# A change to a kernel

A Trainium2 kernel in Tile. Each change is traced through the code before it is run; then its result is given, and at the end why.

## The inputs

From the reference program:

~~~python
D_MODEL = 1024
BATCH = 1
SEQ = 512
DEPTH = 1
GRID_W = 64
D_MIX = 256
N_BRANCH = 4
EPS = 1e-6
HY_ORDER = 2
HY_SHORT = 3
HY_BANDS = 16
HY_EMB = 2 * HY_BANDS + 1
HY_FFN = 64
HY_TARGET = 1e-2
HY_FAST_DECAY = 0.3
HY_SLOW_DECAY = 1.5
FN_GROUPS = 4
MLA_HEADS = 4
MLA_NOPE = 64
MLA_ROPE = 32
MLA_V = 64
MLA_Q_RANK = 256
MLA_KV_RANK = 128
ROPE_THETA = 10000.0
Q_BLOCK = 128
NA_HEADS = 4
NA_HEAD_DIM = D_MIX // NA_HEADS
NA_WIN_R = 8
NA_WIN_C = 16
N_EXPERTS = 16
EC_CAPACITY_FACTOR = 2
D_FF_EXPERT = 1024
PLE_DIM = 256
HY_COLS = 3 * D_MIX
FN_COLS = D_MIX
NA_COLS = 3 * D_MIX
GATE_COLS = N_BRANCH * D_MODEL
IN_SIZES = (HY_COLS, FN_COLS, MLA_Q_RANK, MLA_KV_RANK, MLA_ROPE, NA_COLS, GATE_COLS)
IN_COLS = sum(IN_SIZES)
kernel_name = "hybrid_hyena_fnet_mla_natten_ec_moe_encoder"
~~~

The reference program's inputs, by name, type and shape:

~~~text
x: float32 [1, 512, 1024]
p: float32 [1, 1, 512, 256]
norm1_g: float32 [1, 1024]
w_in: float32 [1, 1024, 6304]
b_gate: float32 [1, 4096]
hy_conv_w: float32 [1, 3, 768]
hy_conv_b: float32 [1, 768]
hf_w1: float32 [1, 33, 64]
hf_b1: float32 [1, 64]
hf_freq: float32 [1, 2, 64]
hf_w2: float32 [1, 64, 64]
hf_b2: float32 [1, 64]
hf_w3: float32 [1, 64, 1024]
hy_skip: float32 [1, 2, 256]
q_norm_g: float32 [1, 256]
w_uq: float32 [1, 256, 384]
kv_norm_g: float32 [1, 128]
w_ukv: float32 [1, 128, 512]
rpb: float32 [1, 4, 15, 31]
w_br: float32 [1, 4, 256, 1024]
w_out: float32 [1, 1024, 1024]
norm2_g: float32 [1, 1024]
w_router: float32 [1, 1024, 16]
w_e_gate: float32 [1, 16, 1024, 1024]
w_e_up: float32 [1, 16, 1024, 1024]
w_e_down: float32 [1, 16, 1024, 1024]
norm3_g: float32 [1, 1024]
w_ple_gate: float32 [1, 1024, 1024]
w_ple_proj: float32 [1, 256, 1024]
final_g: float32 [1024]
~~~

## The kernel

This version passes the check below. Parts that the changes do not touch are left out, as marked.

~~~python
import math
from contextlib import ExitStack, contextmanager
import numpy as np
import concourse.bass as bass
from concourse import mybir
F32 = mybir.dt.float32
F32R = mybir.dt.float32r
I32 = mybir.dt.int32
U32 = mybir.dt.uint32
AF = mybir.ActivationFunctionType
ALU = mybir.AluOpType
AX = mybir.AxisListType
PSUM = bass.MemoryType.PSUM
DRAM = bass.MemoryType.DRAM
D = 1024
T = 512
R, C = 8, 64
NE, CAP = 16, 64
EPS = 1e-6
NEG = -1.0e30
TWO_PI_1 = 6.28125
TWO_PI_2 = float(np.float32(2 * math.pi - 6.28125))
TWO_PI_3 = float(np.float32(2 * math.pi - 6.28125 - float(np.float32(2 * math.pi - 6.28125))))
MAGIC = 12582912.0
PI_CLAMP = 3.1415925
TP = np.arange(T)
NAT = (TP % R) * C + TP // R
PAR = np.array([r * C + 2 * c2 + par for par in range(2) for c2 in range(32) for r in range(8)])
NW = 18
BIG = 10
HEAP = 26
MB = 11
EP = 9
NP = 14
LP = 100
FN = (2, 4)
XW = (0, 3)
SQP = (0, 2)
LB, LS, LC = 100, 0, 100
JOBS = {0: [("b", LB, 1), ("b", LB, 2)], 1: [("s", LS, 0), ("b", LB, 3)], 2: [("c", LC, 0)], 3: [("s", LS, 1)], 4: [("c", LC, 1)], 5: [("s", LS, 2)], 6: [("c", LC, 2)], 7: [("s", LS, 3)], 8: [("c", LC, 3)], 9: [("s", LS, 4)], 10: [("c", LC, 4)], 11: [("s", LS, 5)], 12: [("c", LC, 5)], 13: [("s", LS, 6)], }
KS = 4
SOLO = (14, 15)
TPOOL = 1
NB0 = 1
SM = {}
def _smalls_layout():
    off = 0
    for name, n in (("g1", 8), ("bg", 32), ("cw0", 6), ("cw1", 6), ("cw2", 6), ("cb", 6), ("sk", 4), ("qg", 2),
                    ("kg", 1), ("g3", 8), ("g2", 8), ("fr0", 1), ("fr1", 1), ("fb1", 1), ("fb2", 1)):
        SM[name] = (off, n)
        off += n
    return off
NSM = _smalls_layout()
def shape_constants():
# ... lines 55 to 78 left out
    c["c_rope"] = np.stack([np.tile(co, (4, 1)), np.tile(si, (4, 1))], axis=1)
# ... lines 80 to 87 left out
    wb = win.copy()
    wb[0] = 0.0
# ... lines 90 to 98 left out
        masks.append(np.repeat(np.where(ok, 0.0, NEG), 8, axis=1))
# ... lines 100 to 102 left out
    c["c_nat"] = np.tile(NAT[None, :], (128, 1))
    return {k: np.ascontiguousarray(v, dtype=np.float32) for k, v in c.items()}
def layouts(inp):
# ... lines 106 to 136 left out
    def put(name, v):
        off, n = SM[name]
        v = np.asarray(v).reshape(n, -1).T
        sm[:v.shape[0], off:off + n] = v
# ... lines 141 to 150 left out
    put("fr0", a["hf_freq"][0, 0])
    put("fr1", a["hf_freq"][0, 1])
    put("fb1", a["hf_b1"][0])
    put("fb2", a["hf_b2"][0])
    o["sm"] = sm
    o["hf_w1"] = a["hf_w1"][0]
# ... lines 157 to 171 left out
def body(tc, nc, A, out, dbg=None, stop=None):
    with ExitStack() as ctx:
        _body(ctx, tc, nc, A, out, dbg or {}, stop)
def _body(ctx, tc, nc, A, out, dbg, stop):
    act, dve, pool, pe, sp = nc.scalar, nc.vector, nc.gpsimd, nc.tensor, nc.sync
    def tap(name, ap, idx=None):
        if name in dbg:
            sp.dma_start(dbg[name] if idx is None else dbg[name][idx], ap)
    p0 = ctx.enter_context(tc.tile_pool(name="p0", bufs=1))
    dram = ctx.enter_context(tc.tile_pool(name="dram", bufs=1, space=DRAM))
    psum = ctx.enter_context(tc.tile_pool(name="psum", bufs=1, space=PSUM))
    NBANK = {"mm": 2, "pj": 1, "y": 1, "b": 2, "t": 2}
    def ps(tag):
        return psum.tile([128, 512], F32, name=f"ps_{tag}", tag=tag, bufs=NBANK[tag])
    sm = p0.tile([128, NSM], F32, name="sm")
    act.dma_start(sm, A["sm"])
    ident = p0.tile([128, 128], F32, name="ident")
    ones = p0.tile([128, 1], F32, name="ones")
    dve.memset(ones, 1.0)
    rfil = p0.tile([128, 4], F32, name="rfil")
    tiny = ctx.enter_context(tc.tile_pool(name="tiny", bufs=1))
    rbs = p0.tile([128, 512], F32, name="rbs")
    def S(name, i=0):
        o, n = SM[name]
        return sm[:, o + i:o + i + 1]
    hbg = p0.tile([128, 32], F32, name="hbg")
    dve.tensor_scalar(hbg, sm[:, SM["bg"][0]:SM["bg"][0] + 32], 0.5, None, op0=ALU.mult)
    def small(n, tag, dt=F32, bufs=8):
        return tiny.tile([128, 16], dt, name=tag, tag=tag, bufs=bufs)[:, :n]
    def rows(ap, b):
        return bass.AP(tensor=ap.tensor, offset=ap.offset + b * 16 * D, ap=[[D, 16], [C * D, 8], [1, D]])
    def rstd(v, scale, out=None, tag="r"):
        n = v.shape[1]
        ve = small(n, tag + "v", bufs=2)
        dve.tensor_scalar(ve, v, scale, EPS, op0=ALU.mult, op1=ALU.add)
        i = small(n, tag + "i", I32, bufs=2)
        dve.tensor_scalar(i, ve.bitcast(I32), 1, None, op0=ALU.arith_shift_right)
        dve.tensor_scalar(i, i, -1.0, 1597463007.0, op0=ALU.mult, op1=ALU.add)
        y = i.bitcast(F32)
        t = small(n, tag + "t", bufs=2)
        for it in range(3):
            dve.tensor_mul(t, y, y)
            dve.scalar_tensor_tensor(t, t, -0.5, ve, op0=ALU.mult, op1=ALU.mult)
            if it == 2:
                y2 = out if out is not None else small(n, tag + "o", bufs=2)
            else:
                y2 = y
            dve.scalar_tensor_tensor(y2, t, 1.5, y, op0=ALU.add, op1=ALU.mult)
            y = y2
        return y
    def row_bcast(r, tag="b"):
        p = ps(tag)
        for b in range(4):
            pe.matmul(p[:, b * 128:(b + 1) * 128], r[:, b:b + 1].to_broadcast([128, 128]), ident,
                      start=True, stop=True)
        return p
    ring = ctx.enter_context(tc.tile_pool(name="ring", bufs=6))
    mpool = ctx.enter_context(tc.tile_pool(name="mp", bufs=1))
    def MT(name, dt=F32):
        return mpool.tile([128, 512], dt, name=name, tag="m", bufs=MB)
    def YT(name, dt=F32R):
        return mpool.tile([128, 512], dt, name=name, tag="y", bufs=8)
    ctxL = ctx.enter_context(ExitStack())
    ctxR = ctx.enter_context(ExitStack())
    hpool = ctxL.enter_context(tc.tile_pool(name="hT", bufs=1))
    wsp = ctxL.enter_context(tc.tile_pool(name="wsplit", bufs=2))
    gp = ctxL.enter_context(tc.tile_pool(name="gp", bufs=1))
    rb = ctxL.enter_context(tc.tile_pool(name="rb", bufs=4))
    ctxB = ctxR.enter_context(ExitStack())
    pin = ctxB.enter_context(tc.tile_pool(name="pin", bufs=8, side="right"))
    heap = ctxB.enter_context(tc.tile_pool(name="heap", bufs=HEAP, side="right"))
    def H(name, dt=F32):
        return heap.tile([128, 512], dt, name=name, tag="h")
    def PIN(name):
        return pin.tile([128, 512], F32, name=name, tag="p")
    def U_():
        return gp.tile([128, 528], F32, name="U", tag="U", bufs=2)
    wq = {}
    def wload(key, src):
        t = ring.tile([128, 1024], F32, name="w", tag="w")
        sp.dma_start(t, src)
        wq[key] = t
    def wsplit(key):
        raw = wq.pop(key)
        hi = wsp.tile([128, 1024], F32R, name="whi", tag="whi")
        act.copy(hi, raw)
        lo = wsp.tile([128, 1024], F32R, name="wlo", tag="wlo")
        dve.tensor_sub(lo, raw, hi.bitcast(F32))
        return hi, lo
    def split(name, v, alloc=H, eng=dve):
        n, w = v.shape
        hi = (YT if name == "ht" else alloc)(name + "h", F32R)[0:n, 0:w]
        lo = (YT if name == "P" else MT if name == "M" else alloc)(name + "l", F32R)[0:n, 0:w]
        act.copy(hi, v)
        eng.tensor_sub(lo, v, hi.bitcast(F32))
        return hi, lo
    def mms(p, w, ws, m, ms, start, stop):
        mm3(p, w[0][:, ws], w[1][:, ws], m[0][:, ms], m[1][:, ms], start, stop)
    act.dma_start(ident, A["c_id"])
    zt = H("zt")
    act.dma_start(zt[0:33], A["c_z"])
    w1 = H("w1")
    act.dma_start(w1[0:33, 0:64], A["hf_w1"])
    act.dma_start(w1[0:64, 64:128], A["hf_w2"])
    hhi = [hpool.tile([128, 512], F32R, name=f"hhi{k}") for k in range(8)]
    hlo = [hpool.tile([128, 512], F32R, name=f"hlo{k}") for k in range(8)]
    xt_ = []
    for i in range(4):
        t = ring.tile([128, 1024], F32, name="w", tag="w")
        sp.dma_start(t.rearrange("p (k t) -> p k t", k=2), A["xT"][:, 2 * i:2 * i + 2])
        if i in XW:
            wload(XW.index(i), A["w_in"][XW.index(i)])
        xt_.append(t)
    w01 = []
    for k in range(8):
        x = xt_[k // 2][:, (k % 2) * 512:(k % 2 + 1) * 512]
        act.activation(hhi[k], x, AF.Copy, scale=S("g1", k))
        dve.scalar_tensor_tensor(hlo[k], x, S("g1", k), hhi[k].bitcast(F32), op0=ALU.mult, op1=ALU.subtract)
        if k == 1:
            w01.append(wsplit(0))
    w01.append(wsplit(1))
    sq = None
    for k in range(8):
        x = xt_[k // 2][:, (k % 2) * 512:(k % 2 + 1) * 512]
        s2 = H("sq")
        if k in SQP:
            pool.tensor_mul(s2, x, x)
        else:
            act.activation(s2, x, AF.Square)
        if sq is None:
            sq = s2
        else:
            dve.tensor_add(sq, sq, s2)
    w3 = [H("w3a"), H("w3b")]
    for o in range(2):
        sp.dma_start(w3[o][0:64], A["hf_w3"][:, o * 512:(o + 1) * 512])
    win = []
    for i in range(4):
        t = YT("win", F32)
        sp.dma_start(t, A["c_win"][:, i])
        win.append(t)
    wload(2, A["w_in"][2])
    ht = []
    for i in range(4):
        t = H("ht")
        sp.dma_start(t, A["c_ht"][i])
        ht.append(t)
    for m in range(3, 6):
        wload(m, A["w_in"][m])
    p = ps("t")
    for b in range(4):
        pe.matmul(p[:, b:b + 1], sq[:, b * 128:(b + 1) * 128], ones, start=True, stop=True)
    act.copy(rbs, row_bcast(rstd(p[:, 0:4], 1.0 / D)))
    def sin_layer(p, fr, fb):
        a = H("sa")[0:64]
        dve.tensor_scalar(a, p, S(fb)[0:64], S(fr)[0:64], op0=ALU.add, op1=ALU.mult)
        k = H("sk")[0:64]
        dve.tensor_scalar(k, a, 1.0 / (2 * math.pi), MAGIC, op0=ALU.mult, op1=ALU.add)
        dve.tensor_scalar(k, k, MAGIC, None, op0=ALU.subtract)
        for c in (TWO_PI_1, TWO_PI_2, TWO_PI_3):
            dve.scalar_tensor_tensor(a, k, -c, a, op0=ALU.mult, op1=ALU.add)
        dve.tensor_scalar(a, a, PI_CLAMP, -PI_CLAMP, op0=ALU.min, op1=ALU.max)
        act.activation(a, a, AF.Sin)
        return a
    def mm3(p, whi, wlo, mhi, mlo, start, stop):
        pe.matmul(p, whi, mhi, start=start, stop=False)
        pe.matmul(p, whi, mlo, start=False, stop=False)
        pe.matmul(p, wlo, mhi, start=False, stop=stop)
    def proj(whi, wlo):
        p = ps("mm")
        for k in range(8):
            s = slice(k * 128, (k + 1) * 128)
            mm3(p, whi[:, s], wlo[:, s], hhi[k], hlo[k], k == 0, k == 7)
        return p
    def proj_in(m, dst, view=None):
        p = proj(*(w01[m] if m < 2 else wsplit(m)))
        if view is None:
            dve.tensor_mul(dst, p, rbs)
        else:
            dve.tensor_mul(view(dst), p.rearrange("p (c a r) -> p a c r", a=2, r=8),
                           rbs.rearrange("p (c a r) -> p a c r", a=2, r=8))
    UC = []
    for m in range(6):
        U = U_()
        dve.memset(U[:, 0:1], 0.0)
        dve.memset(U[:, 527:528], 0.0)
        proj_in(m, U[:, 8:520])
        dve.tensor_copy(U[:, 1:8], U[:, 512:519])
        dve.tensor_copy(U[:, 520:527], U[:, 9:16])
        t1 = H("c1")
        act.activation(t1, U[:, 8:520], AF.Identity, bias=S("cb", m), scale=S("cw1", m))
        dve.scalar_tensor_tensor(t1, U[:, 0:512], S("cw0", m), t1, op0=ALU.mult, op1=ALU.add)
        uc = H("uc")
        ov = uc.rearrange("p (a c r) -> p a c r", a=2, r=8)
        u2 = U[:, 16:528].rearrange("p (c a r) -> p a c r", a=2, r=8)
        t2 = t1.rearrange("p (c a r) -> p a c r", a=2, r=8)
        for par in range(2):
            dve.scalar_tensor_tensor(ov[:, par], u2[:, par], S("cw2", m), t2[:, par], op0=ALU.mult, op1=ALU.add)
        tap("uc", uc, m)
        UC.append(uc)
        if m == FN[0]:
            p = ps("b")
            pe.matmul(p[0:64], w1[0:33, 0:64], zt[0:33], start=True, stop=True)
            h1 = sin_layer(p[0:64], "fr0", "fb1")
        if m == FN[1]:
            p = ps("b")
            pe.matmul(p[0:64], w1[0:64, 64:128], h1, start=True, stop=True)
            h2 = sin_layer(p[0:64], "fr1", "fb2")
    ht = [split("ht", t) for t in ht]
    Pt, Mt = [], []
    prs = ps("t")
    for i in range(4):
        fb = []
        for o in range(2):
            p = ps("b")
            pe.matmul(p, h2[:, i * 128:(i + 1) * 128], w3[o][0:64], start=True, stop=True)
            f = H("fb")
            dve.tensor_mul(f, p, win[i])
            fb.append(f)
        P_, M_, Q_ = H("P"), H("M"), H("Q")
        for o in range(2):
            s = slice(o * 256, (o + 1) * 256)
            dve.tensor_add(P_[:, s], fb[o][:, 0:256], fb[o][:, 256:512])
            dve.tensor_sub(M_[:, s], fb[o][:, 0:256], fb[o][:, 256:512])
            act.activation(fb[o], fb[o], AF.Square)
            pool.tensor_add(Q_[:, s], fb[o][:, 0:256], fb[o][:, 256:512])
        Pt.append(split("P", P_, eng=dve))
        Mt.append(split("M", M_, eng=dve))
        for j in range(4):
            pe.matmul(prs[:, i * 4 + j:i * 4 + j + 1], Q_[:, j * 128:(j + 1) * 128], ones, start=True, stop=True)
    q4 = small(16, "q4", bufs=1)
    act.copy(q4, prs[:, 0:16])
    rq = small(4, "rq", bufs=1)
    dve.tensor_reduce(rq, q4.rearrange("p (i j) -> p j i", i=4), axis=AX.X, op=ALU.add)
    rstd(rq, 1.0, out=rfil)
    tap("rfil", rfil)
    KR, KI = [], []
    for fc in range(2):
        fs = slice(fc * 128, (fc + 1) * 128)
        fi = slice(256 + fc * 128, 256 + (fc + 1) * 128)
        for src, sl, dst in ((Pt, fs, KR), (Mt, fi, KI)):
            pr = []
            for par in (1, 0):
                p = ps("b")
                for j in range(2):
                    mms(p, ht[par * 2 + j], sl, src[par * 2 + j], slice(0, 512), j == 0, j == 1)
                if par:
                    od = H("od")
                    act.copy(od, p)
            kk = [MT("K0"), MT("K1")]
            dve.tensor_add(kk[0], p, od)
            dve.tensor_sub(kk[1], p, od)
            dst.append(kk)
    if stop == "filter":
        return
    hi_t = []
    for fc in range(2):
        r = []
        for tab in range(2):
            t = H("hi")
            sp.dma_start(t, A["c_hi"][fc, :, tab])
            r.append(t)
        hi_t.append(r)
    def long_conv(z, o):
        zt = []
        for par in range(2):
            p = ps("t")
            for j in range(2):
                for c in range(2):
                    pe.transpose(p[:, j * 256 + c * 128:j * 256 + (c + 1) * 128],
                                 z[c][:, par * 256 + j * 128:par * 256 + (j + 1) * 128], ident)
            zt.append(split("zt", p))
        Aq, Wq = [], []
        for fc in range(2):
            zz = []
            for tab in range(2):
                sl = slice(tab * 256 + fc * 128, tab * 256 + (fc + 1) * 128)
                p = ps("b")
                for par in range(2):
                    for j in range(2):
                        mms(p[:, par * 256:(par + 1) * 256], ht[par * 2 + j], sl, zt[par],
                            slice(j * 256, (j + 1) * 256), j == 0, j == 1)
                od = H("od")
                act.copy(od[:, 0:256], p[:, 256:512])
                q = H("ZZ")
                dve.tensor_add(q[:, 0:256], p[:, 0:256], od[:, 0:256])
                dve.tensor_sub(q[:, 256:512], p[:, 0:256], od[:, 0:256])
                zz.append(q)
            zr, zi = zz
            s = slice(o * 256, (o + 1) * 256)
            y, m1 = H("yy"), H("m1")
            for h in range(2):
                hs = slice(h * 256, (h + 1) * 256)
                kr, ki = KR[fc][h][:, s], KI[fc][h][:, s]
                dve.tensor_mul(y[:, hs], zr[:, hs], kr)
                dve.tensor_mul(m1[:, hs], zi[:, hs], ki)
                dve.tensor_mul(zr[:, hs], zr[:, hs], ki)
                dve.tensor_mul(zi[:, hs], zi[:, hs], kr)
            dve.tensor_sub(y, y, m1)
            dve.tensor_add(zr, zr, zi)
            a_, w_ = H("AA"), H("WW")
            for t, v in ((a_, y), (w_, zr)):
                dve.tensor_add(t[:, 0:256], v[:, 0:256], v[:, 256:512])
                dve.tensor_sub(t[:, 256:512], v[:, 0:256], v[:, 256:512])
            Aq.append(a_)
            Wq.append(w_)
        res = []
        for c in range(2):
            p = ps("b")
            for par in range(2):
                n = 0
                for fc in range(2):
                    for tab, src in ((0, Aq), (1, Wq)):
                        pe.matmul(p[:, par * 256:(par + 1) * 256],
                                  src[fc][:, par * 256 + c * 128:par * 256 + (c + 1) * 128],
                                  hi_t[fc][tab][:, par * 256:(par + 1) * 256], start=n == 0, stop=n == 3)
                        n += 1
            t = H("cv")
            act.activation(t, p, AF.Identity, bias=0.0, scale=rfil[:, o * 2 + c:o * 2 + c + 1])
            dve.scalar_tensor_tensor(t, z[c], S("sk", o * 2 + c), t, op0=ALU.mult, op1=ALU.add)
            res.append(t)
        return res
    Y = {}
    @contextmanager
    def later(n):
        c = tc.cur_priority
        tc.cur_priority = c + n
        yield
        if not n:
            return
        tc.cur_priority = c
    def put_y(n, c, t):
        if "y" in dbg:
            t2 = H("ytap")
            act.copy(t2, t)
            tap("y", t2, n * 2 + c)
        hi = YT("yh")
        act.copy(hi, t)
        lo = YT("yl")
        dve.tensor_sub(lo, t, hi.bitcast(F32))
        Y[n, c] = hi, lo
    z = UC[4:6]
    cv = long_conv(z, 0)
    z = []
    for c in range(2):
        t = H("z1")
        dve.tensor_mul(t, cv[c], UC[c])
        z.append(t)
    cv = long_conv(z, 1)
    for c in range(2):
        t = H("yt")
        dve.tensor_mul(t.rearrange("p (c a r) -> p a c r", a=2, r=8),
                       cv[c].rearrange("p (a c r) -> p a c r", a=2, r=8),
                       UC[2 + c].rearrange("p (a c r) -> p a c r", a=2, r=8))
        put_y(0, c, t)
    M = [MT(f"M{d}") for d in range(8)]
    first = [True] * 8
    def gates(n):
        wbr = []
        for d in range(8):
            wload(("g", n, d), A["w_in"][18 + n * 8 + d])
            t = rb.tile([128, 256], F32, name="wb", tag="wb")
            sp.dma_start(t, A["w_br"][n * 8 + d])
            wbr.append(t)
        for d in range(8):
            bh = rb.tile([128, 256], F32R, name="bh", tag="bh", bufs=2)
            act.copy(bh, wbr[d])
            bl = rb.tile([128, 256], F32R, name="bl", tag="bl", bufs=2)
            dve.tensor_sub(bl, wbr[d], bh.bitcast(F32))
            p = proj(*wsplit(("g", n, d)))
            g = gp.tile([128, 512], F32, name="sg", tag="sg", bufs=3)
            dve.tensor_mul(g, p, rbs)
            act.activation(g, g, AF.Tanh, bias=hbg[:, n * 8 + d:n * 8 + d + 1], scale=0.5)
            q = ps("pj")
            for c in range(2):
                s = slice(c * 128, (c + 1) * 128)
                mm3(q, bh[:, s], bl[:, s], Y[n, c][0], Y[n, c][1], c == 0, c == 1)
            if first[d]:
                dve.scalar_tensor_tensor(M[d], g, 1.0, q, op0=ALU.add, op1=ALU.mult)
                first[d] = False
            else:
                dve.scalar_tensor_tensor(g, g, 1.0, q, op0=ALU.add, op1=ALU.mult)
                dve.tensor_add(M[d], M[d], g)
    if stop == "hyena":
        return
    for m in range(12, 18):
        wload(m, A["w_in"][m])
    rpb = [H("rpb0"), H("rpb1")]
    for i in range(2):
        sp.dma_start(rpb[i].rearrange("p (h m) -> p h m", h=2), A["rpb"][:, 2 * i:2 * i + 2])
    mk = [H("mk0"), H("mk1")]
    sp.dma_start(mk[0][:, 0:448], A["c_mask"][:, 0:448])
    sp.dma_start(mk[1][:, 0:192], A["c_mask"][:, 448:640])
    BM = {}
    for typ, (m0, nk, mt, mo) in enumerate(((64, 192, 0, 0), (0, 256, 0, 192), (0, 192, 1, 0))):
        for pair in range(2):
            t = H("BM")
            for hh in range(2):
                pool.tensor_add(t[:, hh * nk:(hh + 1) * nk], rpb[pair][:, hh * 256 + m0:hh * 256 + m0 + nk],
                                mk[mt][:, mo:mo + nk])
            BM[typ, pair] = t
    na = []
    for i in range(6):
        t = PIN("na")
        proj_in(12 + i, t)
        na.append(t)
    vch = []
    p = ps("t")
    vt = H("vch")
    for c in range(2):
        pe.transpose(p[:, c * 128:(c + 1) * 128], na[4 + c][:, 0:128], ident)
        pe.transpose(p[:, 256 + c * 128:256 + (c + 1) * 128], na[4 + c][:, 384:512], ident)
    act.copy(vt[0:64, 0:256], p[0:64, 0:256])
    act.copy(vt[64:128, 0:256], p[64:128, 256:512])
    vch.append(vt[:, 0:256])
    for i in range(1, 4):
        p = ps("t")
        vt = H("vch")
        for c in range(2):
            pe.transpose(p[:, c * 128:(c + 1) * 128], na[4 + c][:, 128 * i - 64:128 * i + 64], ident)
        act.copy(vt[:, 0:256], p[:, 0:256])
        vch.append(vt[:, 0:256])
    KB = ((0, 24, 0), (8, 32, 1), (24, 32, 1), (40, 24, 2))
    PIECES = (((0, 64, 0, 0), (64, 192, 1, 0)), ((0, 128, 1, 0), (128, 256, 2, 0)),
              ((0, 128, 2, 0), (128, 256, 3, 0)), ((0, 128, 3, 0), (128, 192, 0, 64)))
    for pair in range(2):
        py = ps("y")
        for b in range(4):
            k0, nkc, typ = KB[b]
            nk = nkc * 8
            if b % 2 == 0:
                pb = [ps("b"), ps("b")]
                for bb in (b, b + 1):
                    kk0, kn = KB[bb][0] * 8, KB[bb][1] * 8
                    for hh in range(2):
                        hs = slice(hh * 64, (hh + 1) * 64)
                        pe.matmul(pb[hh][:, (bb % 2) * 256:(bb % 2) * 256 + kn],
                                  na[pair][hs, bb * 128:(bb + 1) * 128],
                                  na[2 + pair][hs, kk0:kk0 + kn], start=True, stop=True)
            s = H("s")
            sv = s[:, 0:2 * nk].rearrange("p (h k) -> p h k", h=2)
            for hh in range(2):
                dve.scalar_tensor_tensor(sv[:, hh], pb[hh][:, (b % 2) * 256:(b % 2) * 256 + nk], 0.125,
                                         BM[typ, pair][:, hh * nk:(hh + 1) * nk], op0=ALU.mult, op1=ALU.add)
            mx, nm, sm_, ri = small(2, "nmx", bufs=4), small(2, "nnm", bufs=4), small(2, "nsm", bufs=4), small(2, "nri", bufs=4)
            dve.reduce_max(mx, sv, axis=AX.X)
            dve.tensor_scalar(nm, mx, -1.0, None, op0=ALU.mult)
            for hh in range(2):
                act.activation(sv[:, hh], sv[:, hh], AF.Exp, bias=nm[:, hh:hh + 1], accum_out=sm_[:, hh:hh + 1])
            dve.reciprocal(ri, sm_)
            for hh in range(2):
                dve.tensor_scalar(sv[:, hh], sv[:, hh], ri[:, hh:hh + 1], None, op0=ALU.mult)
            pt = ps("t")
            PTt = H("PTn")
            for i, (a0, a1, vc, ro) in enumerate(PIECES[b]):
                n = a1 - a0
                for hh in range(2):
                    o = i * 256 + hh * 128
                    pe.transpose(pt[0:ro + n, o:o + 128], sv[:, hh, a0 - ro:a1], ident)
                act.copy(PTt[ro:ro + n, i * 256:(i + 1) * 256], pt[ro:ro + n, i * 256:(i + 1) * 256])
            for i, (a0, a1, vc, ro) in enumerate(PIECES[b]):
                n = a1 - a0
                for hh in range(2):
                    o = i * 256 + hh * 128
                    pe.matmul(py[hh * 64:(hh + 1) * 64, b * 128:(b + 1) * 128],
                              vch[vc][ro:ro + n, pair * 128 + hh * 64:pair * 128 + (hh + 1) * 64],
                              PTt[ro:ro + n, o:o + 128], start=i == 0, stop=i == 1)
        put_y(3, pair, py)
    gates(0)
    if stop == "na":
        return
    for m in range(8, 12):
        wload(m, A["w_in"][m])
    rope = []
    for i in range(2):
        t = H("rope")
        sp.dma_start(t, A["c_rope"][:, i])
        rope.append(t)
    wuq = []
    for k in range(2):
        t = H("wuq")
        sp.dma_start(t, A["w_uq"][:, k])
        wuq.append(split("wuq", t))
    wukv = H("wukv")
    sp.dma_start(wukv, A["w_ukv"])
    wukv = split("wukv", wukv)
    cs_, sq_ = [], []
    for i in range(3):
        t = PIN("cq")
        proj_in(8 + i, t)
        s = PIN("sq")
        act.activation(s, t, AF.Square)
        cs_.append(t)
        sq_.append(s)
    p = ps("t")
    for b in range(4):
        s = slice(b * 128, (b + 1) * 128)
        pe.matmul(p[:, b:b + 1], sq_[0][:, s], ones, start=True, stop=False)
        pe.matmul(p[:, b:b + 1], sq_[1][:, s], ones, start=False, stop=True)
        pe.matmul(p[:, 4 + b:5 + b], sq_[2][:, s], ones, start=True, stop=True)
    rq_ = rstd(p[:, 0:4], 1.0 / 256, tag="q")
    rk_ = rstd(p[:, 4:8], 1.0 / 128, tag="k")
    cn = []
    pq = row_bcast(rq_)
    for i in range(2):
        t = H("cn")
        dve.scalar_tensor_tensor(t, cs_[i], S("qg", i), pq, op0=ALU.mult, op1=ALU.mult)
        cn.append(split("cn", t))
    pk = row_bcast(rk_)
    t = H("cn")
    dve.scalar_tensor_tensor(t, cs_[2], S("kg"), pk, op0=ALU.mult, op1=ALU.mult)
    cn.append(split("cn", t))
    every = slice(0, 512)
    p = PIN("kpe")
    proj_in(11, p)
    kr1, kr2 = H("kr1"), H("kr2")
# ... lines 688 to 695 left out
    for m in range(4):
        p = ps("b")
        for k in range(2):
            mms(p, wuq[k], slice(m * 128, (m + 1) * 128), cn[k], every, k == 0, k == 1)
        if m < 2:
            act.copy(qT[2 * m][0:64], p[0:64])
# ... lines 702 to 709 left out
    for m in range(2):
        p = ps("b")
        mms(p, wukv, slice(m * 128, (m + 1) * 128), cn[2], every, True, True)
        act.copy(kT[2 * m][0:64], p[0:64])
        act.copy(kT[2 * m + 1][0:64], p[64:128])
    V = [H("V0"), H("V1")]
    for i in range(2):
        p = ps("b")
        for j in range(2):
            b = 2 * i + j
            mms(p[:, j * 256:(j + 1) * 256], cn[2], slice(b * 128, (b + 1) * 128), wukv, slice(256, 512), True, True)
        act.copy(V[i], p)
    sc = 96.0 ** -0.5
    for pair in range(2):
        PT = {}
        for hh in range(2):
            h = 2 * pair + hh
            q_, k_ = split("qT", qT[h][0:96], eng=dve), split("kT", kT[h][0:96], eng=dve)
            Pq = []
            for b in range(4):
                p = ps("b")
                mms(p, q_, slice(b * 128, (b + 1) * 128), k_, slice(0, 512), True, True)
                mx = small(1, "mmx", bufs=4)
                dve.reduce_max(mx, p, axis=AX.X)
# ... lines 734 to 762 left out
    for i in range(4):
        t = H("ft")
        sp.dma_start(t, A["c_ft"][i])
        ft.append(split("ft", t))
    c64 = H("c64")
    sp.dma_start(c64[:, 0:256], A["c_c64"])
# ... lines 769 to 773 left out
    uk = []
    for par in range(2):
        p = ps("t")
        for j in range(2):
            for c in range(2):
                pe.transpose(p[:, j * 256 + c * 128:j * 256 + (c + 1) * 128],
                             ut[c][:, par * 256 + j * 128:par * 256 + (j + 1) * 128], ident)
        uk.append(split("uk", p))
    for c in range(2):
        e = [H("eC"), H("eS")]
        for par in range(2):
            p = ps("b")
            for j in range(2):
                mms(p, uk[par], slice(j * 256 + c * 128, j * 256 + (c + 1) * 128), ft[par * 2 + j], slice(0, 512),
                    j == 0, j == 1)
            act.copy(e[0][:, par * 256:(par + 1) * 256], p[:, 0:256])
            act.copy(e[1][:, par * 256:(par + 1) * 256], p[:, 256:512])
        p = ps("b")
        pe.matmul(p, c64[:, 0:128], e[0], start=True, stop=False)
        pe.matmul(p, c64[:, 128:256], e[1], start=False, stop=True)
        xo = H("xo")
        act.copy(xo[:, 0:256], p[:, 256:512])
# ... lines 796 to 803 left out
    xr = ctx.enter_context(tc.tile_pool(name="xr", bufs=1, side="right", reuse_waits="tile"))
    X = [xr.tile([128, D], F32, name=f"X{b}") for b in range(4)]
    nat = xr.tile([128, T], F32, name="nat")
    ia = xr.tile([128, 32], F32, name="ia")
    iap = xr.tile([128, 8], F32, name="iap")
    ii = xr.tile([128, 16], I32, name="ii")
    wr = xr.tile([128, 8, 16], F32, name="wr")
    wo = ctxR.enter_context(tc.tile_pool(name="wo", bufs=8, side="right", reuse_waits="tile"))
    def load_out(half):
        r_ = []
        for kp in range(4):
            wload("o", A["w_out"][half * 4 + kp])
            raw = wq.pop("o")
            for kk in range(2):
                r = raw[:, kk * 512:(kk + 1) * 512]
                hi = wo.tile([128, 512], F32R, name="woh", tag="woh")
                act.copy(hi, r)
                lo = wo.tile([128, 512], F32R, name="wol", tag="wol")
# ... lines 822 to 832 left out
    xl = ctx.enter_context(tc.tile_pool(name="xl", bufs=1, reuse_waits="tile"))
    def XH(name, dt=F32):
        return xl.tile([128, 512], dt, name=name, tag="x", bufs=8)
    xT = [[XH("xT"), XH("xT")] for b in range(4)]
    xe = xl.tile([128, D], F32, name="xe")
    grow = xl.tile([128, D], F32, name="grow")
    same = xl.tile([128, 64], F32, name="same")
    one = xl.tile([128, 128], F32, name="one")
    e6 = [xl.tile([128, 64], F32, name=f"e6{i}") for i in range(2)]
    WG = [xl.tile([128, D], F32, name=f"WG{k}") for k in range(8)]
    zp = ctx.enter_context(tc.tile_pool(name="zp", bufs=5, reuse_waits="tile"))
    h2d = dram.tile([T, D], F32, name="h2d")
    ppd = dram.tile([T, D], F32, name="ppd")
    def ZT(name):
        return zp.tile([128, D], F32, name=name, tag="z")
    pT = ZT("pT")
    wpp = [ZT("wpp") for k in range(2)]
    def bcast_row(t, ap):
        act.dma_start(t, bass.AP(tensor=ap.tensor, offset=ap.offset, ap=[[0, 128], [1, D]]))
    MG = []
    for d in range(8):
        hi = YT(f"Mh{d}")
        act.activation(hi, M[d], AF.Copy, scale=0.5)
        lo = MT("Ml", F32R)
        dve.scalar_tensor_tensor(lo, M[d], 0.5, hi.bitcast(F32), op0=ALU.mult, op1=ALU.subtract)
# ... lines 858 to 868 left out
    lgw = [xl.tile([128, 64], F32, name=f"lgw{i}") for i in range(2)]
# ... lines 870 to 875 left out
    def sumsq(t, acc, junk):
        act.activation(junk, t, AF.Square, accum_out=acc)
    def half_row(ap, b, h):
        r = rows(ap, b)
        return bass.AP(tensor=r.tensor, offset=r.offset + h * 512, ap=[*r.ap[:-1], [1, 512]])
    def project(b):
        for h in range(2):
            q = ps(("pj", "y")[h])
            for k in range(2):
                pe.matmul(q, pT[:, k * 512 + b * 128:k * 512 + (b + 1) * 128],
                          wpp[k][:, h * 512:(h + 1) * 512], start=k == 0, stop=k == 1)
            st = MT("st")
            act.activation(st, q, AF.Copy, scale=0.5)
            sp.dma_start(half_row(ppd[:], b, h), st)
# ... lines 890 to 892 left out
            p = ps("mm")
# ... lines 894 to 933 left out
    big = ctx.enter_context(tc.tile_pool(name="big", bufs=BIG, side="right", reuse_waits="tile"))
# ... lines 935 to 960 left out
    pv = p[:, 0:32].rearrange("p (a e) -> p a e", a=2)
    pe.matmul(pv, one, tv[:, :, 1, :], start=True, stop=True)
    m = xe[:, 704:720]
    dve.tensor_tensor(m, tv[:, 1, 0], pv[:, 1], op=ALU.is_ge)
# ... lines 965 to 969 left out
    dve.tensor_copy(ii, ia[:, 0:16])
    for par in range(2):
        r = slice(par * 64, (par + 1) * 64)
        dve.tensor_copy(iap[r], ia[r, 0:16].rearrange("p (a b) -> p a b", b=2)[:, :, par])
    tap("ia", ia)
    for b in range(4):
        h2 = ZT("h2")
        dve.scalar_tensor_tensor(h2, X[b], r2[:, b:b + 1], grow, op0=ALU.mult, op1=ALU.mult)
        act.dma_start(rows(h2d[:], b), h2)
    Z = [ZT(f"Z{b}") for b in range(2)]
    dst = [small(1, f"dst{i}", bufs=1) for i in range(2)]
# ... lines 981 to 985 left out
    for k in range(8):
        sp.dma_start(WG[k], A["w_ple_gate"][k])
        act.activation(WG[k], WG[k], AF.Copy, scale=S("g3", k))
    def parts(hi, lo, v, eng=dve):
        act.copy(hi, v)
        eng.tensor_sub(lo, v, hi.bitcast(F32))
    def xparts(b):
        r_ = []
        for i in range(2):
            r_.append((MT("xTh", F32R), YT("xTl")))
            parts(*r_[i], xT[b][i], pool)
        return r_
    nsplit = 0
    def gsplit(k, h, eng=dve):
        nonlocal nsplit
        hi, lo = gh_[nsplit % 2], gl_[nsplit % 2]
        nsplit += 1
        parts(hi, lo, WG[k][:, h * 512:(h + 1) * 512], eng)
        return hi, lo
    def base(i):
        bp, h = divmod(i, 2)
        p = [ps("b"), ps("b")]
        for k in range(8):
            gh, gl = gsplit(k, h, pool)
            for j in range(2):
                hi, lo = xps[2 * bp + j][k // 4]
                t = slice((k % 4) * 128, (k % 4 + 1) * 128)
                mm3(p[j], hi[:, t], lo[:, t], gh, gl, k == 0, k == 7)
        for j in range(2):
            act.copy(Z[2 * bp + j][:, h * 512:(h + 1) * 512], p[j])
# ... lines 1016 to 1027 left out
    def wtile(src):
        nonlocal n_w
        n_w += 1
        if n_w % (BIG + 6) < 6:
            t = ring.tile([128, 1024], F32, name="w", tag="w")
        else:
            t = big.tile([128, 1024], F32, name="w2", tag="w2")
        if src is not None:
            sp.dma_start(t, src)
        return t
    ys = [MT("ys"), MT("ys")]
    sg = XH("sg")
# ... lines 1040 to 1042 left out
    def fetch(e):
        r = slice((e % 2) * 64, (e % 2 + 1) * 64)
        g = pool.indirect_dma_start(out=xe[r], out_offset=None, in_=h2d[:],
                                in_offset=bass.IndirectOffsetOnAxis(ap=ii[0:64, e:e + 1], axis=0))
        p = ps("t")
        for k in range(8):
            pe.transpose(p[:, k * 64:(k + 1) * 64], xe[r, k * 128:(k + 1) * 128], ident[r, r])
        act.copy(xts[e % 2].rearrange("p a b -> p (a b)"), p)
        return g
# ... lines 1052 to 1059 left out
        g, u = ps("mm"), ps("mm")
# ... lines 1061 to 1068 left out
    def paired(y, lt, w, k0=0, k1=8):
        for k in range(k0, k1):
            for h in range(2):
                pe.matmul(y[h * 64:(h + 1) * 64], lt[:, k % 4, k // 4, :], w[k][:, h * 512:(h + 1) * 512],
                          start=k == 0, stop=k == 7)
# ... lines 1074 to 1086 left out
    def scatter(s_, hi, lo, add):
        for b in range(4):
            for h in range(2):
                p = ps("b")
                t = s_[:, b * 128:(b + 1) * 128]
                pe.matmul(p, t, hi[h], start=True, stop=False)
                pe.matmul(p, t, lo[h], start=False, stop=True)
                s = slice(h * 512, (h + 1) * 512)
                dve.tensor_add(add[b][:, s], add[b][:, s], p)
# ... lines 1096 to 1108 left out
    def correct():
        sel, yTh, yTl = rowsT.pop(0)
        ch, cl = [[MT("ch", F32R) for h in range(2)] for i in range(2)]
        for h in range(2):
            c = ps("pj")
            for k in range(8):
                gh, gl = gsplit(k, h)
                t = slice((k % 4) * 128, (k % 4 + 1) * 128)
                mm3(c, yTh[k // 4][:, t], yTl[k // 4][:, t], gh, gl, k == 0, k == 7)
            parts(ch[h], cl[h], c)
        scatter(sel, ch, cl, Z)
    def embed():
        for b in range(4):
            for h in range(2):
                pool.dma_start(pp[b][h], half_row(ppd[:], b, h))
        for i in range(2):
            pool.indirect_dma_start(out=ppg[i], out_offset=None, in_=ppd[:].rearrange("t (h d) -> (t h) d", h=2),
                                    in_offset=bass.IndirectOffsetOnAxis(ap=dsti[i], axis=0))
        for i in range(2):
# ... lines 1128 to 1131 left out
        for i, e in enumerate(SOLO):
            v = p[:, i * 64:(i + 1) * 64]
            pe.matmul(v, ia[0:64, e:e + 1].to_broadcast([64, 128]), ident[0:64, 0:64], start=True, stop=True)
            dve.tensor_scalar(e6[i], v, iap[:, 6:7], None, op0=ALU.is_equal)
        dve.tensor_scalar(same, p[:, 64:128], ia[:, 14:15], None, op0=ALU.is_equal)
# ... lines 1137 to 1152 left out
    def spread_rows(m, y, t):
        q = ps("b")
        for h in range(2):
            pe.matmul(q[h * 64:(h + 1) * 64], m[h], y[h], start=True, stop=True)
        dve.tensor_add(t, t, q)
    def row_rstd(v, tag, junk):
        a = small(1, tag + "a", bufs=2)
        sumsq(v, a, junk)
        q = ps("t")
        pe.matmul(q[:, 0:1], one, a, start=True, stop=True)
        return rstd(q[:, 0:1], 1.0 / D, tag=tag)
    def finish_start(x_, xgT, junk):
        p = ps("t")
        for k in range(4):
            pe.transpose(p[:, k * 128:(k + 1) * 128], x_[:, k * 128:(k + 1) * 128], ident)
        act.copy(xgT, p)
        r = row_rstd(x_, "u", junk)
        dve.tensor_scalar(r, r, 0.5, None, op0=ALU.mult)
        return r
    def finish_gate(c, xgT, k0, k1):
        paired(c, xgT.rearrange("p (a b c) -> p a b c", a=4, b=2), WG, k0, k1)
    def finish_end(i, x_, c, r, zg, junk):
        act.activation(zg, c, AF.Tanh, scale=r)
        dve.scalar_tensor_tensor(zg, zg, 1.0, ppg[i], op0=ALU.add, op1=ALU.mult)
        dve.tensor_add(x_, x_, zg)
        r = row_rstd(x_, "w", junk)
        dve.scalar_tensor_tensor(x_, x_, r, fin, op0=ALU.mult, op1=ALU.mult)
    fetch(0)
    for e in range(NP):
# ... lines 1182 to 1186 left out
        down(e, wd)
        for job, n, a_ in JOBS.get(e, ()):
            with later(n):
                {"b": base, "s": spread, "c": lambda j: correct()}[job](a_)
        if e == EP:
            pp = [[YT("PP", F32) for i in range(2)] for b in range(2)] + [
# ... lines 1193 to 1222 left out
    c15 = ps("mm")
# ... lines 1224 to 1253 left out
    for i in range(2):
        pool.indirect_dma_start(out=out.rearrange("t (h d) -> (t h) d", h=2),
                                out_offset=bass.IndirectOffsetOnAxis(ap=dsti[i], axis=0), in_=xg[i], in_offset=None)
_OUT = "out_0_dram"
def kernel(**inputs):
# ... lines 1259 to 1263 left out
    for name, v in layouts(inputs).items():
        key = f"in_{name}_dram"
        arrays[key] = v
        aps[name] = nc.dram_tensor(key, v.shape, mybir.dt.from_np(v.dtype), kind="ExternalInput").ap()
    out = nc.dram_tensor(_OUT, (T, D), F32, kind="ExternalOutput").ap()
# ... lines 1269 to 1273 left out
~~~

## The check

Each version is built for the chip and then run in the instruction-level simulator with its race detector on. The run must end, and the outputs must be finite and agree with the reference within bounds. A version can fail by a data race, a semaphore race, a deadlock, NaN or inf, wrong values, a read of memory that it has not written, or a refusal by the build. The simulator fills memory that was never written with NaN and refuses most reads of bytes that still belong to an earlier tile. Tile gives a tile its slot at its first write; tiles of one tag take their slots in the order in which the code first writes them, while other ready work may be reordered; a deadlock over slots is found when the kernel is built.

## Change 1, to the kernel above

~~~diff
--- before.py
+++ after.py
@@ -376,7 +376,8 @@
         if m == FN[1]:
             p = ps("b")
             pe.matmul(p[0:64], w1[0:64, 64:128], h1, start=True, stop=True)
-            h2 = sin_layer(p[0:64], "fr1", "fb2")
+            h2 = split("h2", sin_layer(p[0:64], "fr1", "fb2"))
+            w3 = [split("w3", w3[o][0:64]) for o in range(2)]
     ht = [split("ht", t) for t in ht]
     Pt, Mt = [], []
     prs = ps("t")
@@ -384,7 +385,7 @@
         fb = []
         for o in range(2):
             p = ps("b")
-            pe.matmul(p, h2[:, i * 128:(i + 1) * 128], w3[o][0:64], start=True, stop=True)
+            mms(p, h2, slice(i * 128, (i + 1) * 128), w3[o], slice(0, 512), True, True)
             f = H("fb")
             dve.tensor_mul(f, p, win[i])
             fb.append(f)
@@ -395,8 +396,8 @@
             dve.tensor_sub(M_[:, s], fb[o][:, 0:256], fb[o][:, 256:512])
             act.activation(fb[o], fb[o], AF.Square)
             pool.tensor_add(Q_[:, s], fb[o][:, 0:256], fb[o][:, 256:512])
-        Pt.append(split("P", P_, eng=dve))
-        Mt.append(split("M", M_, eng=dve))
+        Pt.append(split("P", P_, eng=pool))
+        Mt.append(split("M", M_, eng=pool))
         for j in range(4):
             pe.matmul(prs[:, i * 4 + j:i * 4 + j + 1], Q_[:, j * 128:(j + 1) * 128], ones, start=True, stop=True)
     q4 = small(16, "q4", bufs=1)
@@ -430,7 +431,7 @@
         for tab in range(2):
             t = H("hi")
             sp.dma_start(t, A["c_hi"][fc, :, tab])
-            r.append(t)
+            r.append(split("hi", t, eng=pool))
         hi_t.append(r)
     def long_conv(z, o):
         zt = []
@@ -473,8 +474,8 @@
             for t, v in ((a_, y), (w_, zr)):
                 dve.tensor_add(t[:, 0:256], v[:, 0:256], v[:, 256:512])
                 dve.tensor_sub(t[:, 256:512], v[:, 0:256], v[:, 256:512])
-            Aq.append(a_)
-            Wq.append(w_)
+            Aq.append(split("A", a_, eng=dve))
+            Wq.append(split("W", w_, eng=dve))
         res = []
         for c in range(2):
             p = ps("b")
@@ -482,9 +483,9 @@
                 n = 0
                 for fc in range(2):
                     for tab, src in ((0, Aq), (1, Wq)):
-                        pe.matmul(p[:, par * 256:(par + 1) * 256],
-                                  src[fc][:, par * 256 + c * 128:par * 256 + (c + 1) * 128],
-                                  hi_t[fc][tab][:, par * 256:(par + 1) * 256], start=n == 0, stop=n == 3)
+                        mms(p[:, par * 256:(par + 1) * 256],
+                            src[fc], slice(par * 256 + c * 128, par * 256 + (c + 1) * 128),
+                            hi_t[fc][tab], slice(par * 256, (par + 1) * 256), n == 0, n == 3)
                         n += 1
             t = H("cv")
             act.activation(t, p, AF.Identity, bias=0.0, scale=rfil[:, o * 2 + c:o * 2 + c + 1])
~~~

### Trace

**Step 1. Hunks in order.**
- Hunk 1: `h2` becomes a pair from `split("h2", ...)`, and `w3` becomes two pairs from `split("w3", w3[o][0:64])`. These are six tiles of tag `h`, rows 0:64.
- Hunk 2: the filter matmul becomes `mms` over `h2` and `w3[o]`, PSUM tag `b`, shape [128,512].
- Hunk 3: the low parts of `P` and `M` are computed on `pool` instead of `dve`.
- Hunk 4: each of the four `hi` tables becomes a pair, both tag `h`, low part on `pool`.
- Hunk 5: `Aq` and `Wq` hold pairs from `split("A", ...)` and `split("W", ...)`, tag `h`.
- Hunk 6: the inverse matmul becomes `mms` with `n == 0` and `n == 3`.

**Step 2. Hunk 1, names and bytes.** `sin_layer` returns `H("sa")[0:64]`, so `n, w = 64, 512`. `split` writes `[0:64, 0:512]` of both parts: `act.copy(hi, v)`, then `tensor_sub(lo, v, hi.bitcast(F32))`. The comprehension reads the old `w3` before the name is rebound. Rows 0:64 of the old `w3` came from `sp.dma_start(w3[o][0:64], ...)`. Every byte read later is written first.

**Step 3. Hunk 2, the matmul.** `mms(p, h2, slice(i*128,(i+1)*128), w3[o], slice(0,512), True, True)` gives a stationary [64,128] and a moving [64,512], so the output is [128,512] fp32, one bank. `mm3` sets start on the first of three only and stop on the last. All operands are F32R, as in `proj`. The contraction stays on partitions 0:64 for both. Nothing is wrong here.

**Step 4. Hunk 3, engine legality.** Does `pool` touch PSUM? `P_`, `M_`, the `h` high parts, the `y` low part and the `m` low part are all SBUF. The Trainium skill's PSUM page bars GpSimd from PSUM only. Tile inserts the waits between `act.copy(hi, ...)` and the subtraction. It closes.

**Step 5. Heap slots in the filter loop.** Do 26 slots hold? Before the loop: `UC` 6, the `ht` low parts 4 (their high parts use `YT`), `h2` 2, `w3` 4, total 16.
- i=0: `fb` 2, `P_`, `M_`, `Q_` make 21. The high parts follow and 2 persist.
- i=2: 16+4=20, plus five is 25, plus `Ph` is 26. `Mh` asks for one more, but `fb` has been read by `Q_`, and `P_` is released by its low-part subtraction, whose `y` slot comes from a finished `win`. It proceeds.
- i=3: 16+6=22 and `fb[0]` is 23. `fb[1]` is written after the last matmul reading `h2` and `w3`, which frees those six.

The loop fits. The earlier moment inside m=4 holds `UC` 5, raw `ht` 4, old `w3` 2, `sa` 1 and the new six, 18 in all.

**Step 6. Kernel spectrum stage.** `UC` 6, `ht` low 4, `P` high 4, `M` high 4 and one `od` make 19. The last `kk` pair in tag `m` is written after the last matmul on `Mt`, so the four low parts are gone by then, and 8 of 11 slots are used. It closes.

**Step 7. Hunk 4, tables.** `r.append(split("hi", t, eng=pool))` runs four times. `name` is neither `ht`, `P` nor `M`, so both parts come from `H`: 8 slots instead of 4. The raw tiles go as they are split. Entering `long_conv`, the heap holds `UC` 6 + `ht` low 4 + `hi` 8 = 18. Which of these can leave during the first call? `UC[4:6]` is read by the skip term after the inverse matmuls, `UC[0:2]` makes `z1`, `UC[2:4]` makes `yt`, and `ht` and `hi_t` are needed by `long_conv(z, 1)`. None can.

**Step 8. First call, fc=0.** `zt` adds 2 pairs: 22. Two `ZZ`: 24, `od` gone. `yy` and `m1`: 26. The subtraction frees `m1` and the add frees `zi`: 24. `AA`, `WW`: 26. `y` and `zr` are then finished: 24 (18 + 4 + `a_`, `w_`). Split `A`: `Ah` 25, `Al` 26, and `a_` goes: 25. Split `W`: `Wh` 26, and `Wl` wants a 27th slot. Is there a way out? The fc=1 forward matmuls need only `ht`, `zt` and the two `b` banks, which fc=0 has already evacuated. They can run ahead, and they are the last readers of `zt`. Four slots come free, so `Wl` gets one. This place can be passed.

**Step 9. First call, fc=1.** Held: 18 plus `Ah0, Al0, Wh0, Wl0` = 22. `ZZ` twice: 24. `yy`, `m1`: 26. `m1` and `zi` leave, then `AA`, `WW`: 26. `y`, `zr` leave: 24. `Ah1` 25, `Al1` 26, `a_` leaves: 25. `Wh1` 26. `Wl1` is again the 27th. `w_` cannot leave, since the subtraction that writes `Wl1` reads it. `Wh1` is read by the same subtraction.

**Step 10. Can anything be released ahead this time?** The remaining readers of `Ah0, Al0, Wh0, Wl0` are the inverse matmuls for c=0 and c=1, both parities. In each bank the par=0 group ends with fc=1, tab=1, which is `Wq[1]` including the missing `Wl1`. The par=1 reads of `src[0]` follow it in the same bank's TensorE order. The `hi_t` and `ht` tiles are read again by the second call, whose `z` depends on this call's result, and so do the products that last read `UC`. No release precedes `Wl1`, and `Wl1` needs a release. Later `h` tiles cannot help, being first written afterwards. The cycle is closed.

**Step 11. Hunk 6, briefly.** `n` runs 0..3 per parity, so start falls on the first of twelve matmuls and stop on the last. The par=1 start clears bits only after par=0 has finished. Slices are [128,128] by [128,256] into 256 columns. The arithmetic is sound.

**Step 12. Weighing.** The operand, engine and flag changes hold up. The slot demand of 27 against `HEAP = 26` in fc=1 of the first `long_conv` does not depend on timing, since all 26 holders are read at or after the blocked write. The forecast is a slot deadlock found while the kernel is built.

Verdict before the run: it deadlocks (chance of passing: 4 in 100).

### Result

The version deadlocked.

~~~text
DeadlockException: Deadlock detected!
Tile bh_1818 (needed by I-1819, InstTensorCopy from kernel.py::539) is waiting for a slot of tag 'bh' (without tag= or offset=, a tile's tag is its name) of pool 'rb' (bufs=2); all of that tag's slots are held by bh_1730, bh_1774.
Tile wb_1724 (needed by I-1725, InstDMACopy from kernel.py::535) is waiting for a slot of tag 'wb' (without tag= or offset=, a tile's tag is its name) of pool 'rb' (bufs=4); all of that tag's slots are held by wb_1708, wb_1712, wb_1716, wb_1720.
Tile Wl_928 (needed by I-930, InstTensorTensor from kernel.py::266) is waiting for a slot of tag 'h' of pool 'heap' (bufs=26); all of that tag's slots are held by Ah_861, Ah_923, Al_862, Al_924, WW_918, Wh_865, Wh_927, Wl_866, hih_767, hih_773, hih_779, hih_785, hil_768, hil_774, hil_780, hil_786, htl_510, htl_514, htl_518, htl_522, uc_269, uc_306, uc_347, uc_400, uc_441, uc_506.
Tile sg_1895 (needed by I-1896, InstTensorTensor from kernel.py::544) is waiting for a slot of tag 'sg' (without tag= or offset=, a tile's tag is its name) of pool 'gp' (bufs=3); all of that tag's slots are held by sg_1763, sg_1807, sg_1851.
Tile ps_mm_1958 (needed by I-1959, InstMatmult from kernel.py::337) is waiting for a slot of tag 'mm' of pool 'psum' (bufs=2); all of that tag's slots are held by ps_mm_1870, ps_mm_1914.
Tile whi_2042 (needed by I-2043, InstTensorCopy from kernel.py::257) is waiting for a slot of tag 'whi' (without tag= or offset=, a tile's tag is its name) of pool 'wsplit' (bufs=2); all of that tag's slots are held by whi_1954, whi_1998.
Tile w_2801 (needed by I-2802, InstDMACopy from kernel.py::252) is waiting for a slot of tag 'w' (without tag= or offset=, a tile's tag is its name) of pool 'ring' (bufs=6); all of that tag's slots are held by w_1726, w_2082, w_2084, w_2086, w_2088, w_2797.
If the tiles on a line above must be live at the same time, raise bufs= for their tag or give some of them another tag.
[cut]
~~~

## Trying a fix

Steps 9 and 10 found this: `Wl_928` is the missing `Wl1`, behind 26 holders of tag `h`, including four `A` parts. A repair must lower heap demand; tag `y` has four spare slots there, beside the four `ht` high parts, enough for both `A` pairs.

~~~diff
--- before.py
+++ after.py
@@ -475,5 +475,5 @@
                 dve.tensor_add(t[:, 0:256], v[:, 0:256], v[:, 256:512])
                 dve.tensor_sub(t[:, 256:512], v[:, 0:256], v[:, 256:512])
-            Aq.append(split("A", a_, eng=dve))
+            Aq.append(split("A", a_, alloc=YT, eng=dve))
             Wq.append(split("W", w_, eng=dve))
         res = []
~~~

Without the four `A` parts, 22 of the listed holders remain, so `Wl1` is the 23rd of 26. The earlier peak, `yy` and `m1` in fc=0, is 26 and fits. The risk is tag `y`, now full at 8: `Pl` leaves after the spectrum, the first call's `A` pairs leave before the second's arrive, and `put_y` follows the last `ht` and `A` readers. No cycle appears; a later hidden fault is the remaining doubt. Chance of passing: 88 in 100.

The patched version passed the check.

The pass confirms that storing both `A` pairs in tag `y` removes the wait, with every split kept; the patched version was not run on a chip. This cures the fault. It gives up spare `y` slots: four `ht` high parts and four `A` parts fill all 8, so the first `put_y` takes slots that the `ht` high parts leave; its value comes after their last reads in any case. By the same count the `W` pairs could have moved to `YT` instead; that was not run. The sentence that a repair must lower heap demand is too strict: the message also offers a higher `bufs=`, here `HEAP`, and whether SBUF has room for that was not tried. The hunks were not tested one by one.

## Why change 1 failed

By the check's rule, a deadlock over slots is found when the kernel is built: a tag has a fixed number of slots, and a first write that needs one more waits for a last read. Here those last reads came at or after that write. Before the change the tables, `a_` and `w_` stayed raw, one tile each, so the heap held 6 + 4 + 4 + 4 = 18 at the same point.

On a chip. The build stops while the instructions are being ordered, so no program exists and nothing reaches a chip.

The trace in hindsight. The forecast was right, and Steps 9 and 10 decided it; Step 9 holds, and so does Step 10's conclusion. Step 7's "None can" and Step 10's "the products that last read `UC`" are too broad for `UC[4:6]`, whose last reader is the skip term inside the first call; that read still follows the inverse matmuls, so the cycle stands. Step 8's argument is borne out by `Wl_866` among the holders. Steps 5 and 6 are supported, since the build granted slots past the filter and spectrum stages. Step 11's split inverse ran in the patched version, whose outputs agreed with the reference within bounds.

To carry over. When a change splits long-lived tiles into high and low parts in a shared tag, count the tag's holders at each first write in it, above all at the last split before their first reader, including the raw source that the low-part subtraction still reads. Where the count passes the tag's slots, check whether any holder's last read can come before that write.
